# A change to a kernel

A Trainium2 kernel in Tile. Each change is traced through the code before it is run; then its result is given, and at the end why.

## The inputs

From the reference program:

~~~python
D_MODEL = 1024
BATCH = 1
SEQ = 1024
DEPTH = 2
GRID_W = 64
CTX_LEN = 256
HEAD_DIM = 64
SWA_HEADS = 6
SWA_KV_HEADS = 2
WINDOW = 128
GLB_HEADS = 6
GLB_KV_HEADS = 2
MLA_HEADS = 4
MLA_NOPE_DIM = 64
MLA_ROPE_DIM = 32
MLA_V_DIM = 64
MLA_Q_RANK = 256
MLA_KV_RANK = 128
MIX_WIDTH = (SWA_HEADS + GLB_HEADS) * HEAD_DIM + MLA_HEADS * MLA_V_DIM
BLOCK = 128
ROPE_THETA = 10000.0
N_EXPERTS = 16
N_GROUPS = 4
EXPERTS_PER_GROUP = N_EXPERTS // N_GROUPS
TOPK_GROUPS = 1
GROUP_SCORE_TOPK = 2
TOP_K = 2
D_EXPERT = 512
D_SHARED = 512
MOE_BLOCK = 128
EPS = 1e-6
NEG_INF = -1e30
IN_SPLIT_SIZES = (SWA_HEADS * HEAD_DIM, SWA_KV_HEADS * HEAD_DIM, SWA_KV_HEADS * HEAD_DIM,
                  GLB_HEADS * HEAD_DIM, GLB_KV_HEADS * HEAD_DIM, GLB_KV_HEADS * HEAD_DIM,
                  MLA_Q_RANK, MLA_KV_RANK, MLA_ROPE_DIM)
IN_WIDTH = sum(IN_SPLIT_SIZES)
IN_SPLIT_POINTS = tuple(int(p) for p in np.cumsum(IN_SPLIT_SIZES)[:-1])
_drawn_inputs = setup_inputs
def setup_inputs(seed: int = 0) -> dict:
    key = jax.random.key(seed)
    ks = jax.random.split(key, 26)
    L, D, E = DEPTH, D_MODEL, N_EXPERTS
    def nrm(k, shape, s):
        return jax.random.normal(k, shape, jnp.float32) * s
    return {
        "x": nrm(ks[0], (BATCH, SEQ, D), 1.0),
        "c": nrm(ks[1], (BATCH, D), 1.0),
        "ctx": nrm(ks[2], (BATCH, CTX_LEN, D), 1.0),
        "c_ctx": nrm(ks[3], (D,), 1.0),
        "w_mod": nrm(ks[4], (L, D, 6 * D), 0.5 * D ** -0.5),
        "b_mod": nrm(ks[5], (L, 6 * D), 0.02),
        "norm_mix_g": 1.0 + nrm(ks[6], (L, D), 0.1),
        "norm_ffn_g": 1.0 + nrm(ks[7], (L, D), 0.1),
        "w_in": nrm(ks[8], (L, D, IN_WIDTH), D ** -0.5),
        "w_out": nrm(ks[9], (L, MIX_WIDTH, D), MIX_WIDTH ** -0.5),
        "swa_sink": nrm(ks[10], (L, SWA_HEADS), 0.5),
        "glb_q_gain": 1.0 + nrm(ks[11], (L, HEAD_DIM), 0.1),
        "glb_k_gain": 1.0 + nrm(ks[12], (L, HEAD_DIM), 0.1),
        "mla_q_gain": 1.0 + nrm(ks[13], (L, MLA_Q_RANK), 0.1),
        "mla_w_uq": nrm(ks[14], (L, MLA_Q_RANK, MLA_HEADS * (MLA_NOPE_DIM + MLA_ROPE_DIM)), MLA_Q_RANK ** -0.5),
        "mla_kv_gain": 1.0 + nrm(ks[15], (L, MLA_KV_RANK), 0.1),
        "mla_w_ukv": nrm(ks[16], (L, MLA_KV_RANK, MLA_HEADS * (MLA_NOPE_DIM + MLA_V_DIM)), MLA_KV_RANK ** -0.5),
        "router_w": nrm(ks[17], (D, E), D ** -0.5),
        "router_bias": nrm(ks[18], (E,), 0.01),
        "exp_w_gate": nrm(ks[19], (L, E, D, D_EXPERT), D ** -0.5),
        "exp_w_up": nrm(ks[20], (L, E, D, D_EXPERT), D ** -0.5),
        "exp_w_down": nrm(ks[21], (L, E, D_EXPERT, D), D_EXPERT ** -0.5),
        "shr_w_gate": nrm(ks[22], (L, D, D_SHARED), D ** -0.5),
        "shr_w_up": nrm(ks[23], (L, D, D_SHARED), D ** -0.5),
        "shr_w_down": nrm(ks[24], (L, D_SHARED, D), D_SHARED ** -0.5),
        "final_norm_g": 1.0 + nrm(ks[25], (D,), 0.1),
    }
def setup_inputs(seed=0):
    import zlib
    import numpy as np
    out = dict(_drawn_inputs(seed))
    spreads = {}
    factors = {'swa_sink': 8.0, 'glb_q_gain': 5.028, 'glb_k_gain': 6.778, 'mla_q_gain': 4.125}
    for name, (base, spread) in spreads.items():
        noise = np.random.default_rng([zlib.crc32(name.encode()), seed]).standard_normal(out[name].shape)
        drawn = base * np.exp(spread * noise) if base else spread * noise
        out[name] = __import__('jax').numpy.asarray(drawn.astype(out[name].dtype))
    for name, factor in factors.items():
        out[name] = (out[name] * factor).astype(out[name].dtype)
    return out
~~~

## The kernel

This version passes the check below. Parts that the changes do not touch are left out, as marked.

~~~python
from contextlib import ExitStack
import numpy as np
import concourse.bass as bass
import concourse.tile as tile
from concourse import mybir
F32 = mybir.dt.float32
F32R = mybir.dt.float32r
BF16 = mybir.dt.bfloat16
I32 = mybir.dt.int32
AF = mybir.ActivationFunctionType
OP = mybir.AluOpType
AX = mybir.AxisListType
# ... lines 13 to 15 left out
P = 128
D = 1024
KD = D // P
DEPTH = 2
NB = 10
NCB = 2
T = NB * P
CTX = NCB * P
E = 16
# ... lines 25 to 28 left out
GRP = ((0, 448), (448, 896), (896, 1280), (1280, 1696))
# ... lines 30 to 38 left out
WO_AT = (2, 5, 8, 11, 14, 17, 20, 23)
_CONST = (("ident", 128), ("rot", 1536), ("mask", 640),
          ("tok", NB), ("iota", E), ("key16", E), ("key4", 4), ("lev", 8), ("blk", OVF + 1), ("none", 256), ("tri", 128), ("sel", 2))
# ... lines 42 to 46 left out
def host_consts():
# ... lines 48 to 51 left out
    sel = np.zeros((128, 2))
    for j in range(4):
        sel[32 * j, 0] = 1.0
        sel[32 * j + 1, 1] = 1.0
    c["sel"] = sel
# ... lines 57 to 68 left out
    rot = []
    for d in (64, 32):
# ... lines 71 to 79 left out
        rot += [cc.reshape(128, 8, d), ss.reshape(128, 8, d)]
    c["rot"] = np.concatenate(rot, axis=2)
    return np.ascontiguousarray(
        np.concatenate([np.asarray(c[n], np.float32).reshape(128, w) for n, w in _CONST], axis=1))
class Net:
    def __init__(self, tc, I, out, dbg=None):
        self.tc, self.nc, self.I, self.out, self.dbg = tc, tc.nc, I, out, dbg or {}
        self.es = ExitStack()
    def pool(self, es, name, bufs=1, space=None, **kw):
# ... lines 89 to 92 left out
        return es.enter_context(self.tc.tile_pool(name=name, bufs=bufs, **kw))
    def t(self, pool, tag, shape, dt=F32, bufs=None):
        kw = {} if bufs is None else {"bufs": bufs}
        return pool.tile(list(shape), dt, name=tag, tag=tag, **kw)
# ... lines 97 to 111 left out
    def const(self, pool, first, last, q=None):
        a, b = COFF[first][0], COFF[last][1]
        t = self.t(pool, "c_" + first, [P, b - a])
        (q or self.nc.sync).dma_start(t[:], self.I["consts"][:, a:b])
        for n, (x, y) in COFF.items():
            if a <= x and y <= b:
                self.c[n] = t[:, x - a:y - a]
        return t
    def setup(self):
        nc, I = self.nc, self.I
        es = self.es
        self.cp = self.pool(es, "consts")
        self.dr = self.pool(es, "scratch", space=DRAM)
        self.rtp = self.pool(es, "rtp")
        self.sc = self.t(self.rtp, "sc", [P, NB, E])
        cp = self.cp
        self.c = {}
        self.const(cp, "ident", "ident")
        self.early = ExitStack()
        ep = self.pool(self.early, "early")
        tes = ExitStack()
        tp = self.pool(tes, "once")
        c2 = self.const(tp, "tri", "sel")
# ... lines 135 to 143 stand in the diff
        self.oneb = self.t(cp, "oneb", [P, P], BF16)
        nc.vector.memset(self.oneb[:], 1.0)
        self.scT = self.t(ep, "scT", [P, KD, 32])
        nc.vector.memset(self.scT[:], 0.0)
        craw = self.t(tp, "craw", [P, 2, KD])
        nc.scalar.dma_start(craw[:, 0], I["c"].rearrange("o (k p) -> p (o k)", p=P))
        nc.scalar.dma_start(craw[:, 1], I["c_ctx"].rearrange("(k p) -> p k", p=P))
        nc.scalar.activation(self.scT[:, :, 0], craw[:, 0], AF.Silu)
        nc.scalar.activation(self.scT[:, :, 1], craw[:, 1], AF.Silu)
        self.rw = self.t(cp, "rw", [P, KD, 32], F32R)
        rraw = self.t(tp, "rraw", [P, KD, E])
        nc.scalar.dma_start(rraw[:], I["router_w"].rearrange("(k p) e -> p k e", p=P))
        self.split(self.rw[:, :, 0:E], self.rw[:, :, E:2 * E], rraw[:])
        tes.close()
        self.rb = self.t(cp, "rb", [P, E])
        nc.scalar.dma_start(self.rb[:], I["router_bias"].partition_broadcast(P))
        self.mod = [[self.dr.tile([2, D], F32, name=f"mod{l}_{s}", tag=f"mod{l}_{s}") for s in range(6)]
                    for l in range(DEPTH)]
        d = lambda n, s, dt=F32: self.dr.tile(s, dt, name=n, tag=n)
        self.h2 = d("h2", [T + P, D])
        self.S = []
        for l in range(DEPTH):
            self.S.append(dict(
                q=d(f"q{l}", [2, 6, P, T]), k=d(f"k{l}", [2, 2, P, T]),
                v=d(f"v{l}", [8, P, NB, P]), mq=d(f"mq{l}", [2, 4, 96, T]), mk=d(f"mk{l}", [2, 4, 96, T]),
                x=[d(f"x{l}_{b}", [P, D], F32) for b in range(NB)],
                h2=self.h2, f=d(f"f{l}", [T + P, D]), tok=d(f"tok{l}", [NSLOT, 2], F32)))
    def mod_steps(self, pool, ps, l, c0, wtile, q):
        nc, I = self.nc, self.I
        W = MW
        st = {}
# ... lines 175 to 184 left out
        def second():
            m2, hl = ps("m2"), st["hl"]
            nc.tensor.matmul(m2[0:2, 0:W], self.sel[:], hl[:, 0], start=True, stop=False)
            nc.tensor.matmul(m2[0:2, 0:W], self.sel[:], hl[:, 1], start=False, stop=True)
            row = self.t(pool, "mrow", [2, 2, W], bufs=2)
            q.dma_start(row[:, 0], I["b_mod"][l, c0:c0 + W].partition_broadcast(2))
            seg, at = divmod(c0, D)
            if seg in (1, 4):
                g = I["norm_mix_g" if seg == 1 else "norm_ffn_g"][l, at:at + W]
# ... lines 194 to 197 left out
            q.dma_start(self.mod[l][seg][:, at:at + W], row[:, 0])
        return load, first, second
    def first_mods(self, pool, hp, ps, st, w_load, w_split):
        nc, I = self.nc, self.I
        W, n = MW, D // MW
        A, B = st["A"], st["B"] = self.t(hp, "A", [P, D]), self.t(hp, "B", [P, D])
        selb = self.t(pool, "selb", [P, 2, P], F32R)
        nc.scalar.copy(selb[:], self.sel[:].bitcast(F32)[:, :, None].to_broadcast([P, 2, P]))
        todo = [(seg, i * W) for seg in (1, 0) for i in range(n)]
        brow = self.t(pool, "brow", [34, D])
        nc.scalar.dma_start(brow[0:2], I["b_mod"][0, D:2 * D].partition_broadcast(2))
        nc.scalar.dma_start(brow[32:34], I["b_mod"][0, 0:D].partition_broadcast(2))
        grow = self.t(pool, "grow", [P, D])
        nc.scalar.dma_start(grow[:], I["norm_mix_g"][0].partition_broadcast(P))
        ld = []
        def load():
# ... lines 214 to 216 left out
            seg, at = todo[len(ld)]
            c0 = seg * D + at
# ... lines 219 to 233 left out
        for i, (seg, at) in enumerate(todo):
            r = slice(0, 2) if seg else slice(32, 34)
            nc.vector.tensor_tensor(m[r, 0:W], m[r, 0:W], brow[r, at:at + W], op=OP.add)
# ... lines 237 to 244 left out
            if at == 0:
                mt = self.t(hp, "Rr", [P, 16, 64], bufs=2)[:].rearrange("p n d -> p (n d)")
            for s, dst in ((1, A if seg else B), (0, mt)):
                dst, o = dst[:, at:at + W], m2[:, s * W:(s + 1) * W]
                if seg:
                    nc.vector.scalar_tensor_tensor(dst, o, 1.0, grow[:, at:at + W], op0=OP.add, op1=OP.mult)
                else:
                    nc.scalar.copy(dst, o)
            if at + W == D:
                nc.gpsimd.dma_start(self.mod[0][seg][0:1, :], mt[0:1, :])
            if i == 6:
                w_split(0)
    def mrow(self, pool, tag, l, seg, s, bufs=1):
        t = self.t(pool, tag, [P, D], bufs=bufs)
        self.nc.scalar.dma_start(t[:], self.mod[l][seg][s, :].partition_broadcast(P))
        return t
    def norm_r(self, pool, x, h):
        ss = self.t(pool, "ss", [P, 1], bufs=2)
        self.nc.scalar.activation(h[:], x, AF.Square, accum_out=ss[:])
        return self.rinv(pool, ss[:], D)
    def norm_mod(self, x, r, A, B, h):
        nc = self.nc
        nc.vector.scalar_tensor_tensor(h[:], x, r[:], A, op0=OP.mult, op1=OP.mult)
        nc.vector.tensor_tensor(h[:], h[:], B, op=OP.add)
    def transp8(self, hT, h, ps):
        nc = self.nc
        for g in range(2):
            tp = ps(self, "tp", [P, 4, P])
            for j in range(4):
# ... lines 274 to 287 stand in the diff
        pool = self.pool(self.pre_es, "pre", side="right")
        last = l == DEPTH - 1
        rows = {"gate": self.mod[l][5][0 if last else 1, :]}
        if last:
            rows["fg"] = self.I["final_norm_g"]
        else:
            rows["A"], rows["B"] = (self.mod[l + 1][seg][1, :] for seg in (1, 0))
        for b in (NCB, NCB + 1) if last else (0,):
            t = self.pre[b] = self.t(pool, f"x{b}", [P, D])
            nc.sync.dma_start(t[:], self.S[l]["x"][b])
        for n, r in rows.items():
            t = self.pre[n] = self.t(pool, n, [P, D])
            nc.sync.dma_start(t[:], r.partition_broadcast(P))
    def rope(self, out, src, C, Sg, tmp, n, nf):
        nc = self.nc
        d = 4 * nf
        cb = C.rearrange("p (o d) -> p o d", o=1).to_broadcast([P, n, d])
        s5 = src.rearrange("p n (h a f) -> p n h a f", h=2, a=2)
        t5 = tmp.rearrange("p n (h a f) -> p n h a f", h=2, a=2)
        g5 = Sg.rearrange("p (o h a f) -> p o h a f", o=1, h=2, a=2)
        for a in range(2):
            nc.vector.tensor_tensor(t5[:, :, :, a], s5[:, :, :, 1 - a],
                                    g5[:, :, :, a].to_broadcast([P, n, 2, nf]), op=OP.mult)
        nc.vector.tensor_tensor(out, src, cb, op=OP.mult)
        nc.vector.tensor_tensor(out, out, tmp, op=OP.add)
    def qkv(self, l):
        es = ExitStack()
        with es:
            self.projections(l, es)
    def projections(self, l, es):
        nc, I, tc = self.nc, self.I, self.tc
        S = self.S[l]
        pp = self.pool(es, "qkvp", space=PSUM)
        PSB = {"tp": 2, "qkv": 4, "aux": 2}
        ps = lambda s, tag, shape: s.t(pp, tag, shape, bufs=PSB[tag])
        wp = self.pool(es, "qkvw")
        rp = self.pool(es, "qkvr")
        hp = self.pool(es, "qkvh")
# ... lines 326 to 339 stand in the diff
                t = slot(i, F32)
                g, kh = divmod(i, 2)
                a, b = GRP[g]
                nc.sync.dma_start(view(t, i), I["w_in"][l, kh * 512:(kh + 1) * 512, a:b].rearrange(
                    "(k p) n -> p k n", p=P))
            else:
                t = [self.t(hp, "VS", [P, 1024], bufs=2)[:, 0:768], self.t(hp, "sT", [P, 1024], bufs=2)[:, 0:512]]
                nc.sync.dma_start(t[0].rearrange("p (k n) -> p k n", k=2),
                                  I["mla_w_uq"][l].rearrange("(k p) n -> p k n", p=P))
                nc.sync.dma_start(t[1], I["mla_w_ukv"][l])
            raw.append(t)
        def w_split(n):
            while len(split) < min(n + 1, NW):
                i = len(split)
                split.append(i)
                w = 4 * (GRP[i // 2][1] - GRP[i // 2][0]) if i < 8 else 1280
                hi = self.t(wq if i else wp, f"wh{i}", [P, w], F32R)
                lo = slot((i - 1) % 9, F32R)
                wh[i], wl[i] = view(hi, i), view(lo, i)
                if i < 8:
                    self.split(wh[i], wl[i], view(raw[i], i))
                else:
                    for t, a, b in zip(raw[i], (0, 768), (768, 1280)):
                        self.split(wh[i][:, a:b], wl[i][:, a:b], t)
        def mla_w():
            return [(t[:, 0:768].rearrange("p (k n) -> p k n", k=2), t[:, 768:1280]) for t in (wh[8], wl[8])]
        if l == 0:
            mes = ExitStack()
            with mes, tc.manual_schedule(engines={ET.PE, ET.Activation, ET.DVE, ET.Pool}):
                self.first_mods(self.pool(mes, "modw0"), hp, psm, st, w_load, w_split)
        wq = self.pool(es, "qkvx")
        def fetch(b):
            lat = b >= NCB
            s = 0 if lat else 1
            if l and b == 0:
                st.update(self.pre)
            if b == NCB:
                if l:
                    st["gate"] = self.mrow(hp, "gate", l - 1, 5, s)
                st["A"] = self.mrow(hp, "A", l, 1, s)
                st["B"] = self.mrow(hp, "B", l, 0, s)
            if l == 0:
                x = self.t(hp, "x", [P, D], bufs=1)
# ... lines 383 to 390 stand in the diff
        nc.scalar.dma_start(gq[:, 0], I["glb_q_gain"][l].partition_broadcast(P))
        nc.scalar.dma_start(gq[:, 1], I["glb_k_gain"][l].partition_broadcast(P))
        nc.vector.tensor_scalar(gq[:, 0], gq[:, 0], 0.125, None, op0=OP.mult)
        gm = self.t(hp, "gm", [P, 384])
        nc.scalar.dma_start(gm[:, 0:256], I["mla_q_gain"][l].partition_broadcast(P))
        nc.scalar.dma_start(gm[:, 256:384], I["mla_kv_gain"][l].partition_broadcast(P))
        def fronts(b, f):
            x, A, B = f[0], f[-2], f[-1]
            d = {}
            def one():
                if l:
                    (nc.gpsimd if b else nc.vector).tensor_tensor(f[1][:], f[1][:], f[2][:], op=OP.mult)
            def two():
                if l:
                    nc.vector.tensor_tensor(x[:], x[:], f[1][:], op=OP.add)
                    if b >= NCB:
                        nc.sync.dma_start(S["x"][b], x[:])
                d["h"] = f[1] if l else self.t(hp, "h", [P, D], bufs=1)
                d["r"] = self.norm_r(hp, x[:], d["h"])
            def three():
                self.norm_mod(x[:], d["r"], A[:], B[:], d["h"])
            hT = [None, None]
# ... lines 413 to 420 left out
        def product(b, g, hT, half, pt=None):
            kv_only = l == DEPTH - 1 and b < NCB
            a = (384, 0, 128, 256)[g] if kv_only else 0
            c = (448, 192, 384, 416)[g] if kv_only else GRP[g][1] - GRP[g][0]
# ... lines 425 to 432 left out
        if l == 0:
            wt = lambda: self.t(rp, "wmod", [P, KD // 2, MW], bufs=3)
            n = 6 * D // MW
            mods = [self.mod_steps(hp, psm, i // n, i % n * MW, wt, nc.sync) for i in range(2 * D // MW, 2 * n)]
        nmods = len(mods)
        done = {"load": 0, "first": 0}
        def ahead(n):
            while done["load"] < min(n, 2 * nmods):
                mods[done["load"] // 2][0](done["load"] % 2)
                done["load"] += 1
        def mod_slot():
            i = done["first"]
            if i > nmods or not nmods:
                return
            ahead(2 * i + 3)
            if i:
                mods[i - 1][2]()
            if i < nmods:
                mods[i][1]()
            ahead(2 * i + 5)
            done["first"] += 1
        with tc.manual_schedule(engines={ET.PE, ET.Activation, ET.DVE, ET.Pool}):
            hT, fr = fronts(0, first)
# ... lines 456 to 462 stand in the diff
                if b + 1 < NB:
                    hT2, fr = fronts(b + 1, nxt)
                for i in range(8):
                    g, half = divmod(i, 2)
                    if b == 0:
                        w_split(i + 3)
                    if new:
                        if half:
                            product(b, g, hT, 1, pt)
                        else:
                            pt = product(b, g, hT, 0)
                    if b and not half:
                        mod_slot()
                    if i >= 6 and b + 1 < NB:
                        fr[i - 3]()
                    if old:
                        for f in old["late"][i]:
                            f()
                    if new and half:
                        new["ev"][g](pt)
                    if i in (0, 2, 4) and b + 1 < NB:
                        fr[i // 2]()
                    if i == 5 and new:
                        new["rope"]()
                if b + 1 < NB:
                    hT = hT2
                if b + 2 < NB:
                    nxt = fetch(b + 2)
            while nmods and done["first"] <= nmods:
                mod_slot()
    def block_qkv(self, hp, ps, l, b, mla_w, gq, gm):
        nc, S = self.nc, self.S[l]
        lat = b >= NCB
        kv_only = l == DEPTH - 1 and not lat
        j = b - NCB
        blk = slice(b * P, (b + 1) * P)
        Rr = self.t(hp, "Rr", [P, 16, 64], bufs=2)
        VS = self.t(hp, "VS", [P, 8, 2, 64], F32R, bufs=2)
        v3 = lambda p, a, n: p[:, a:a + 64 * n].rearrange("p (n d) -> p n d", d=64)
        g0 = 14 if kv_only else 8
        ng = 16 - g0
        lo = 256 if kv_only else 0
        k0 = lo // P
# ... lines 506 to 512 stand in the diff
        def evA(p):
            if not kv_only:
                nc.scalar.mul(Rr[:, 0:6], v3(p, 0, 6), 0.125)
            nc.scalar.copy(Rr[:, 6:7], v3(p, 384, 1))
        def evB(p):
            nc.scalar.copy(Rr[:, 7:8], v3(p, 0, 1))
            if not kv_only:
                nc.scalar.copy(Rr[:, 8:12], v3(p, 192, 4))
            self.split(VS[:, 0:2, 0], VS[:, 0:2, 1], v3(p, 64, 2))
        def evC(p):
            if not kv_only:
                nc.scalar.copy(Rr[:, 12:16], v3(p, 0, 4))
            else:
                nc.scalar.copy(Rr[:, 14:16], v3(p, 128, 2))
            self.split(VS[:, 2:4, 0], VS[:, 2:4, 1], v3(p, 256, 2))
        def evD(p):
            lt = d["lt"] = self.t(hp, "lt", [P, 384])
            kr = d["kr"] = self.t(hp, "kr", [P, 3, 32], bufs=1)
            s2 = self.t(hp, "s2", [P, 2], bufs=2)
            nc.scalar.activation(lt[:, 256:384], p[:, 256:384], AF.Square, scale=128.0 ** -0.5, accum_out=s2[:, 1:2])
            if not kv_only:
                nc.scalar.activation(lt[:, 0:256], p[:, 0:256], AF.Square, scale=0.0625, accum_out=s2[:, 0:1])
            nc.scalar.copy(kr[:, 0:1], p[:, 384:416].rearrange("p (o d) -> p o d", o=1))
            z = k0 // 2
            r2 = self.rinv(hp, s2[:, z:2], 1, 2 - z, "r2")
            nc.vector.scalar_tensor_tensor(lt[:, 256:384], p[:, 256:384], r2[:, 1 - z:2 - z], gm[:, 256:384],
                                           op0=OP.mult, op1=OP.mult)
            if not kv_only:
                nc.vector.scalar_tensor_tensor(lt[:, 0:256], p[:, 0:256], r2[:, 0:1], gm[:, 0:256],
                                               op0=OP.mult, op1=OP.mult)
        def rope_swa():
            if lat:
                q0 = 6 if kv_only else 0
# ... lines 546 to 553 stand in the diff
                    s4 = s64.rearrange("p (h a f) -> p h a f", h=2, a=2)
                    o4 = gt[:, qk, 1].rearrange("p (h a f) -> p h a f", h=2, a=2)
                    for a in range(2):
                        nc.gpsimd.tensor_tensor(o4[:, :, a], s4[:, :, a], gsw[:, :, 1 - a], op=OP.mult)
        def glb1():
            Rt = d["Rt"] = tmp()
            nc.scalar.activation(Rt[:, g0:16], Rr[:, g0:16], AF.Square)
            sg = self.t(hp, "sg", [P, 8], bufs=2)
# ... lines 562 to 568 stand in the diff
                self.rope(kr[:, 1:2], kr[:, 0:1], c32,
                          s32, kr[:, 2:3], 1, 8)
                kro = kr[:, 1:2]
            MK = d["MK"] = self.t(hp, "MK", [P, 4, 96], bufs=1)
            nc.gpsimd.tensor_copy(MK[:, :, 64:96], kro.to_broadcast([P, 4, 32]))
            rgb = rg[:, 0:ng, None].to_broadcast([P, ng, 64])
            nc.vector.tensor_tensor(Rr[:, g0:16], Rr[:, g0:16], rgb, op=OP.mult)
            if lat:
                self.rope(Rr[:, 8:14], Rr[:, 8:14], gt[:, 0, 0], gt[:, 0, 1], Rt[:, 8:14], 6, 16)
                self.rope(Rr[:, 14:16], Rr[:, 14:16], gt[:, 1, 0], gt[:, 1, 1], Rt[:, 14:16], 2, 16)
            else:
                gb = lambda i, n: gq[:, i].rearrange("p (o d) -> p o d", o=1).to_broadcast([P, n, 64])
                if not kv_only:
                    nc.vector.tensor_tensor(Rr[:, 8:14], Rr[:, 8:14], gb(0, 6), op=OP.mult)
                nc.vector.tensor_tensor(Rr[:, 14:16], Rr[:, 14:16], gb(1, 2), op=OP.mult)
        def latT():
            lt = d["lt"]
            t = d["latT"] = self.t(hp, "sT", [P, 2, 4, P], F32R, bufs=2)
            tp = ps(self, "aux", [P, 4, P])
            for k in range(k0, 3):
                nc.tensor.transpose(tp[:, k], lt[:, k * P:(k + 1) * P], self.ident)
            self.split(t[:, 0, k0:3], t[:, 1, k0:3], tp[:, k0:3])
        def mla():
# ... lines 592 to 599 stand in the diff
                pq3 = pq[:, 0:384].rearrange("p (n d) -> p n d", d=96)
            pk = ps(self, "aux", [P, 512])
            self.mm3(pk[:], latT[:, 0, 2], latT[:, 1, 2], kvh, kvl, True, True)
            pk3 = pk[:].rearrange("p (n d) -> p n d", d=128)
            if not kv_only:
                if lat:
                    qr = self.t(hp, "qr", [P, 2, 4, 32], bufs=1)
                    nc.scalar.mul(qr[:, 0], pq3[:, :, 64:96], MLA_SCALE)
                    nc.scalar.mul(MQ[:, :, 0:64], pq3[:, :, 0:64], MLA_SCALE)
                    self.rope(MQ[:, :, 64:96], qr[:, 0], c32,
                              s32, qr[:, 1], 4, 8)
                else:
                    nc.scalar.mul(MQ[:], pq3, MLA_SCALE)
            nc.scalar.copy(MK[:, :, 0:64], pk3[:, :, 0:64])
            self.split(VS[:, 4:8, 0], VS[:, 4:8, 1], pk3[:, :, 64:128])
            nc.sync.dma_start(S["v"][:, :, b, :].rearrange("h p d -> p h d"),
                              VS[:].rearrange("p h s d -> p h (s d)").bitcast(F32))
        def spill(dst, n, r, srcs):
            HT = self.t(hp, "sT", [P, 2, 4, P], F32R, bufs=2)[0:r]
            tp = ps(self, "aux", [P, 4, P])
            for a, src in enumerate(srcs):
                nc.tensor.transpose(tp[0:r, a], src, self.ident)
# ... lines 622 to 630 left out
        def mq():
            if not kv_only:
                spill(S["mq"][:, :, :, blk], 4, 96, [d["MQ"][:, a] for a in range(4)])
# ... lines 634 to 636 left out
                "late": ((glb1,), (latT, glb2), (mla,), (lambda: q(0),), (mk,), (lambda: q(1),), (mq,), (k,))}
    def attention(self, l, yT, kq, wo_load, wo_split):
        nc, I = self.nc, self.I
        S = self.S[l]
        es = ExitStack()
        with es:
            self.kq = kq
            ap = self.pool(es, "att")
            pp = self.pool(es, "attp", space=PSUM)
            sk = self.t(ap, "sink", [P, 2, 6])
            nc.gpsimd.dma_start(sk[:, 0], I["swa_sink"][l].partition_broadcast(P))
            nc.vector.tensor_scalar(sk[:, 1], sk[:, 0], -1.0, None, op0=OP.mult)
            self.const(ap, "mask", "mask", nc.gpsimd)
            self.prods = []
            units = [(h, r) for h in range(16) for r in [(2, 6), (6, 10)]]
            loaded = {}
            def load(h):
                if h < 16 and h not in loaded:
                    loaded[h] = self.load_head(ap, l, h, loaded.get(h - 1))
            pend = []
            no = lambda: None
            with self.tc.manual_schedule(engines={ET.PE, ET.Activation, ET.DVE, ET.Pool}):
                todo = []
                lag = []
                if l < DEPTH - 1:
                    L = self.load_ctx(ap, l, 0, nc.gpsimd)
                    py = {}
                    for h in range(16):
                        g = min(h // 6, 2)
                        if h in (0, 6):
                            nxt = self.load_ctx(ap, l, g + 1)
                        if h == 12:
                            load(0)
                        q, kt = self.ctx_head(ap, pp, yT, h, L, sk, py)
                        if pend:
                            pend.pop(0)()
                        q["sl"]()
                        if h > 1:
                            k = todo.pop(0)
                            k["t"]()
                            k["pv"]()
                            k["split"]()
                        q["exp"]()
                        pend.append(q["norm"])
                        todo.append(kt)
                        if h in (5, 11):
                            L = nxt
                else:
                    loaded[0] = self.load_head(ap, l, 0, None, nc.gpsimd)
                for n in range(len(units) + 3):
                    qs = []
                    if n < len(units):
                        h, r = units[n]
                        load(h + 1)
                        Pd = {}
                        qs = [self.softmax(ap, pp, l, h, qb, loaded[h], Pd, sk) for qb in range(*r)]
                    parts = len(qs) or 1
                    done = 0
                    LAG = 3 if n < len(units) and units[n][0] < 6 else 2
                    for i in range(parts):
                        if i == min(LAG, parts - 1) and n >= 1:
                            left = todo[done:]
                            todo = left + lag
                            done = 0
                            lag = []
                        q = qs[i] if qs else None
                        k = len(todo) - done
                        m = -(-k // (parts + LAG - i)) if i >= LAG else -(-k // (LAG - i))
                        if not qs:
                            m = k
                        self.tick(q, pend, todo[done:done + m])
                        done += m
                    todo = todo[done:]
                    if n < len(units):
                        lag = self.pv(ap, pp, yT, h, r, loaded[h], Pd)
                    if n == len(units) - 1:
                        for k in range(4):
                            for j in range(2):
                                f = wo_split(k, j)
                                at = WO_AT[2 * k + j]
                                (todo if at < len(todo) else lag).insert(
                                    at if at < len(todo) else at - len(todo), dict(t=no, split=f, pv=no))
                    if n in (15, 17, 19, 21):
                        wo_load((n - 15) // 2)
                    if l == 0 and n in (14, 16, 18):
                        t = (self.h2, self.S[0]["f"], self.S[1]["f"])[(n - 14) // 2]
                        nc.scalar.dma_start(
                            t[T:T + P, :].rearrange("p (a d) -> p a d", d=CTX),
                            self.c["mask"][:, 0:CTX].rearrange("p (o d) -> p o d", o=1).to_broadcast([P, D // CTX, CTX]))
# ... lines 726 to 750 left out
    def load_head(self, ap, l, h, old, q=None):
        nc, S = self.nc, self.S[l]
        L = dict(old) if old else {}
        dma = (q or nc.sync).dma_start
        cut = (0, 7 * P, T) if q else (0, T)
        a0 = CTX if l == DEPTH - 1 else 0
        if h < 12:
            g = h // 6
            kv = (h % 6) // 3
            if h % 3 == 0:
                L["K"] = self.t(self.kq, "K", [P, 2, T], F32R, bufs=2)
                L["V"] = self.t(ap, "V", [P, NB, P], F32R, bufs=2)
            Q = L["Q"] = self.t(self.kq, "Q", [P, 2, T], F32R, bufs=2)
            for a, b in zip(cut, cut[1:]):
                if a:
                    dma = nc.sync.dma_start
                if h % 3 == 0:
                    K, V = L["K"], L["V"]
                    r = slice(64 * kv, 64 * kv + 64)
                    dma(K[0:64, 0, a:b].bitcast(F32), S["k"][0, g, r, a:b])
                    dma(K[64:128, 0, a:b].bitcast(F32), S["k"][0, g, r, a:b])
                    dma(K[0:64, 1, a:b].bitcast(F32), S["k"][1, g, r, a:b])
                u = slice(64 * (h % 2), 64 * (h % 2) + 64)
                aq = max(a, a0)
                for z in range(2):
                    dma(Q[64 * z:64 * z + 64, 0, aq:b].bitcast(F32), S["q"][z, h // 2, u, aq:b])
                if h % 3 == 0:
                    dma(V[:, a // P:b // P].bitcast(F32), S["v"][2 * g + kv, :, a // P:b // P])
        else:
            m = h - 12
            K = self.t(self.kq, "K", [P, 2, T], F32R, bufs=2)
            Q = self.t(self.kq, "Q", [P, 2, T], F32R, bufs=2)
            a = CTX if l == DEPTH - 1 else 0
            for z in range(2):
                nc.sync.dma_start(K[0:96, z].bitcast(F32), S["mk"][z, m])
                nc.sync.dma_start(Q[0:96, z, a:].bitcast(F32), S["mq"][z, m, :, a:])
            V = self.t(ap, "V", [P, NB, P], F32R, bufs=2)
            nc.sync.dma_start(V[:].bitcast(F32), S["v"][4 + m])
            L = {"K": K, "Q": Q, "V": V}
        return L
    def load_ctx(self, ap, l, g, q=None):
        nc, S = self.nc, self.S[l]
        dma = (q or nc.sync).dma_start
        flat = lambda t: t[:].rearrange("p a b -> p (a b)")
        K = flat(self.t(self.kq, "K", [P, 2, T], F32R, bufs=2))
        Q = flat(self.t(self.kq, "Q", [P, 2, T], F32R, bufs=2))
        V = flat(self.t(ap, "V", [P, NB, P], F32R, bufs=2))
        t = slice(0, CTX)
        if g < 2:
            nk = 2
            K = K[:, 0:4 * CTX].rearrange("p (v z t) -> p v z t", v=2, z=2)
            Q = Q[:, 0:6 * CTX].rearrange("p (h t) -> p h t", t=CTX)
            ks = [S["k"][z, g, :, t].rearrange("(v d) t -> d v t", v=2) for z in range(2)]
            dma(K[0:64, :, 0].bitcast(F32), ks[0])
            dma(K[64:128, :, 0].bitcast(F32), ks[0])
            dma(K[0:64, :, 1].bitcast(F32), ks[1])
            for z in range(2):
                dma(Q[64 * z:64 * z + 64].bitcast(F32),
                    S["q"][z, 3 * g:3 * g + 3, :, t].rearrange("h (u d) t -> d (h u) t", u=2))
        else:
            nk = 4
            K = K[:, 0:8 * CTX].rearrange("p (v z t) -> p v z t", v=4, z=2)
            Q = Q[:, 0:8 * CTX].rearrange("p (v z t) -> p v z t", v=4, z=2)
            for z in range(2):
                dma(K[0:96, :, z].bitcast(F32), S["mk"][z, :, :, t].rearrange("h p t -> p h t"))
                dma(Q[0:96, :, z].bitcast(F32), S["mq"][z, :, :, t].rearrange("h p t -> p h t"))
        V = V[:, 0:nk * CTX].rearrange("p (v b d) -> p v b d", v=nk, b=NCB)
        dma(V.bitcast(F32), S["v"][2 * g:2 * g + nk, :, 0:NCB].rearrange("v p b d -> p v b d"))
        return K, Q, V
    def ctx_head(self, ap, pp, yT, h, L, sk, py):
        nc = self.nc
        K, Q, V = L
# ... lines 823 to 884 left out
    def softmax(self, ap, pp, l, h, qb, L, Pd, sk):
        nc = self.nc
        K, Q = L["K"], L["Q"]
# ... lines 888 to 965 left out
    def pv(self, ap, pp, yT, h, r, L, Pd):
        nc = self.nc
        V = L["V"]
# ... lines 969 to 971 left out
        tiles = [(kb, q0, q1) for kb in range(NCB)]
# ... lines 973 to 979 left out
        st = {}
# ... lines 981 to 1016 left out
    def wout_load(self, l, pool, kq):
        raw = [self.t(pool, f"wo{i}", [P, D]) for i in range(KD)]
# ... lines 1019 to 1023 left out
        def split(k, j):
# ... lines 1025 to 1027 left out
            def f():
                lo = self.t(pool, f"wo{(i - 1) % (KD + 1)}", [P, D], F32R)
                h = hi[k][:, j, 0:D]
# ... lines 1031 to 1036 left out
    def wout(self, l, yT, w):
        nc, I = self.nc, self.I
        S = self.S[l]
# ... lines 1040 to 1042 left out
        with es:
# ... lines 1044 to 1048 left out
            for s in ((0,) if last else (1, 0)):
                rows[s] = [self.mrow(rp, n, l, seg, s, bufs=2 - last) for n, seg in (("gate", 2), ("A", 4), ("B", 3))]
            def fetch(b):
                x = self.t(rp, "x", [P, D], bufs=3)
                if l == 0:
                    src = I["x"][0, (b - NCB) * P:(b - NCB + 1) * P] if b >= NCB else I["ctx"][0, b * P:(b + 1) * P]
                else:
                    src = S["x"][b]
                nc.sync.dma_start(x[:], src)
                yh = self.t(rp, "yh", [P, 2, KD, P], F32R, bufs=2)
                self.split(yh[:, 0], yh[:, 1], yT[:, :, b * P:(b + 1) * P])
                return x, yh
            def product(f, n, gate):
# ... lines 1062 to 1067 left out
                def add():
                    g = self.t(rp, "g", [P, 512], bufs=2)
                    nc.vector.tensor_tensor(g[:], o[:], gate[:, c], op=OP.mult)
                    nc.gpsimd.tensor_tensor(x[:, c], x[:, c], g[:], op=OP.add)
                return add
            def norm(b, x, A, B):
                nc.gpsimd.dma_start(S["x"][b], x[:])
                h = self.t(rp, "h", [P, D], bufs=2)
                self.norm_mod(x[:], self.norm_r(rp, x[:], h), A[:], B[:], h)
# ... lines 1077 to 1097 left out
            with self.tc.manual_schedule(engines={ET.PE, ET.Activation, ET.DVE, ET.Pool}):
                f = fetch(b0)
                h = hT = None
                for b in range(b0, NB + 2):
                    if b < NB:
                        gate, A, B = rows[0 if b >= NCB else 1]
                        add0 = product(f, 0, gate)
# ... lines 1105 to 1111 left out
                    if b < NB:
                        add1 = product(f, 1, gate)
                        x = f[0]
                        if b + 1 < NB:
                            f = fetch(b + 1)
# ... lines 1117 to 1119 left out
                    if b < NB:
                        add1()
                        h = norm(b, x, A, B)
# ... lines 1123 to 1125 left out
    def route(self, l, rt, ps):
        nc = self.nc
        S = self.S[l]
        V, G = nc.vector, nc.gpsimd
# ... lines 1130 to 1179 left out
        A = self.t(rt, "A", [P, nb, E], BF16)
        tt(A[:], oh[0][:], oh[1][:], op=OP.add)
        yield
        p1 = ps(self, "tp", [P, nb, E])
        nc.tensor.matmul(p1[:], self.trib[:], A[:], start=True, stop=True)
        p2 = ps(self, "tp", [P, nb, E])
        nc.tensor.matmul(p2[:], self.oneb[:], A[:], start=True, stop=True)
# ... lines 1187 to 1237 left out
        slot = self.t(rt, "slot", [P, nb, 2], I32)
# ... lines 1239 to 1259 left out
    def cell(self, wp, n, dt=F32R):
        return self.t(wp, f"c{n}", [P, 1024], dt)
# ... lines 1262 to 1293 left out
    def y_out(self, hp, l, o, idx, w):
        y = self.t(hp, "y", [P, D], bufs=2)
# ... lines 1296 to 1300 left out
    def moe(self, l):
        nc, I, tc = self.nc, self.I, self.tc
        S = self.S[l]
# ... lines 1304 to 1306 left out
        with es:
            pp = self.pool(es, "moep", space=PSUM)
            wp = self.pool(es, "moew")
# ... lines 1310 to 1314 left out
            def fetch(src=None, idx=None, hr=None):
                hr = hr or self.t(hp, "hr", [P, D], bufs=2)
                if idx is None:
                    nc.sync.dma_start(hr[:], src)
                else:
                    nc.gpsimd.indirect_dma_start(out=hr[:], out_offset=None, in_=S["h2"][:, :],
                                                 in_offset=bass.IndirectOffsetOnAxis(ap=idx, axis=0))
                return hr
# ... lines 1323 to 1348 left out
            def top_up():
                while todo and len(raws) < RAWS and len(free) > 2:
                    kind, e, i, u = x = todo.pop(0)
                    n = free.pop(0)
                    raws.append((x, n, self.cell(wp, n, F32)))
                    self.load_half(raws[-1][2], kind, i, u, shr if e < 0 else srcs[e])
            def piece(n=1):
                for _ in range(n):
                    if raws and len(free) > 1:
                        x, c, r = raws.pop(0)
                        held[x] = [free.pop(0), free.pop(0)]
                        hi, lo = W[x] = [self.cell(wp, m) for m in held[x]]
# ... lines 1361 to 1373 left out
            def sh_out(b, o, n):
                c = slice(n * 512, n * 512 + 512)
                if n == 0:
                    sh[0] = self.t(hp, "y", [P, D], bufs=2)
# ... lines 1378 to 1381 left out
            with tc.manual_schedule(engines={ET.PE, ET.Activation, ET.DVE, ET.Pool}):
                routing = self.route(l, rt, ps)
                blocks = list(range(b0, NB))
                hr = {b0: fetch(S["h2"][b0 * P:(b0 + 1) * P, :])}
# ... lines 1386 to 1390 left out
                for b in blocks + [NB]:
                    if b < NB:
                        if b + 1 < NB:
                            hr[b + 1] = fetch(S["h2"][(b + 1) * P:(b + 2) * P, :])
# ... lines 1395 to 1424 left out
                    if b == NB - 1:
                        hr = [fetch(idx=self.gidx[:, i:i + 1]) for i in range(2)]
                rt_es.close()
                def ahead():
                    cells = [free.pop(0) for _ in OV]
                    raw = [self.cell(wp, c, F32) for c in cells]
# ... lines 1431 to 1433 left out
                    hr = fetch(idx=self.gidx[:, 2 * E:2 * E + 1])
                    self.prefetch(l)
                    return raw, [c for c in range(CELLS) if c not in cells], hr
                first = self.routed(l, hp, ps, two, outp, fetch, hidden, both, hr, piece, release, ahead, gus, ds_)
            nov = nc.values_load(self.flag[0:1, E:E + 1], min_val=0, max_val=OVF,
                                 skip_runtime_bounds_check_because="bounded by the number of assignments")
            with tc.For_i(0, nov, 1) as i:
                self.overflow(l, hp, wp, i, *first, fetch, both, two, outp, ps)
    def routed(self, l, hp, ps, two, outp, fetch, hidden, both, hr, piece, release, ahead, gus, ds_):
        nc, tc = self.nc, self.tc
        S = self.S[l]
# ... lines 1445 to 1450 left out
        for e in range(E + 1):
# ... lines 1452 to 1455 left out
            if more:
                hr = [fetch(idx=self.gidx[:, 2 * e + 2 + i:2 * e + 3 + i]) for i in range(2)]
# ... lines 1458 to 1521 left out
        nc, I = self.nc, self.I
# ... lines 1523 to 1527 left out
    def overflow(self, l, hp, wp, i, raw, cells, hr, fetch, both, two, outp, ps):
# ... lines 1529 to 1535 left out
        fetch(idx=ge[:, 1:2], hr=hr)
# ... lines 1537 to 1539 left out
        for n, x in enumerate(OV):
            w[x] = hi, lo = [self.cell(wp, c) for c in cells[2 * n:2 * n + 2]]
# ... lines 1542 to 1551 left out
    def final(self):
        nc, I = self.nc, self.I
        es = ExitStack()
        with es:
            fp = self.pool(es, "fin")
            gate, fg = self.pre["gate"], self.pre["fg"]
            for b in range(NCB, NB):
                x, y = self.gather(fp, DEPTH - 1, b, 4)
                nc.gpsimd.tensor_tensor(y[:], y[:], gate[:], op=OP.mult)
                nc.vector.tensor_tensor(x[:], x[:], y[:], op=OP.add)
                o = self.t(fp, "o", [P, D], bufs=2)
                ss = self.t(fp, "ss", [P, 1], bufs=2)
                nc.scalar.activation(o[:], x[:], AF.Square, accum_out=ss[:])
                r = self.rinv(fp, ss[:], D)
# ... lines 1566 to 1603 left out
def kernel(**inputs):
# ... lines 1605 to 1607 left out
    arrays, I = {}, {}
    for name in _INS + ["consts"]:
        a = host_consts() if name == "consts" else np.ascontiguousarray(inputs[name])
        arrays[f"in_{name}_dram"] = a
        I[name] = nc.dram_tensor(f"in_{name}_dram", a.shape, mybir.dt.from_np(a.dtype), kind="ExternalInput").ap()
    out = nc.dram_tensor("out_0_dram", (1, 1024, D), F32, kind="ExternalOutput").ap()
# ... lines 1614 to 1617 left out
~~~

## The check

Each version is built for the chip and then run in the instruction-level simulator with its race detector on. The run must end, and the outputs must be finite and agree with the reference within bounds. A version can fail by a data race, a semaphore race, a deadlock, NaN or inf, wrong values, a read of memory that it has not written, or a refusal by the build. The simulator fills memory that was never written with NaN and refuses most reads of bytes that still belong to an earlier tile. Tile gives a tile its slot at its first write; tiles of one tag take their slots in the order in which the code first writes them, while other ready work may be reordered; a deadlock over slots is found when the kernel is built. The race detector takes semaphore waits and drains, with what follows from them, as order. Queue order serves between TensorE's matmuls and transposes, except in the row-tile case below; on another engine it does not order a compute instruction's write after an earlier compute instruction's read, whatever the distance. It also counts as data races, when nothing orders them, two engines on one PSUM bank and 32-partition quadrant, reads included; two matmuls from different row tiles of one tiling mode into one bank and quadrant; and two Pool instructions in which different Q7 cores both read or both write the same 16 partitions, the cores being counted from each operand's start partition. A wait on an engine's compute instruction covers its earlier compute instructions. Most reads of SBUF or PSUM bytes last written under another tensor's name are refused, padding included.

## Change 1, to the kernel above

~~~diff
--- before.py
+++ after.py
@@ -135,9 +135,7 @@
         self.ident = self.c["ident"]
         self.mhalf = self.t(cp, "mhalf", [P, 1])
         nc.vector.memset(self.mhalf[:], -0.5)
-        self.mone = self.t(cp, "mone", [P, 1])
-        nc.vector.memset(self.mone[:], -1.0)
-        self.sel = self.t(cp, "selr", [P, 2], F32R)
+        self.sel = self.t(ep, "selr", [P, 2], F32R)
         nc.scalar.copy(self.sel[:], c2[:, 128:130])
         self.trib = self.t(cp, "trib", [P, P], BF16)
         nc.scalar.copy(self.trib[:], c2[:, 0:128])
@@ -274,14 +272,14 @@
                 k = 4 * g + j
                 nc.tensor.transpose(tp[:, j], h[:, k * P:(k + 1) * P], self.ident)
             self.split(hT[:, 0, 4 * g:4 * g + 4], hT[:, 1, 4 * g:4 * g + 4], tp[:])
-    def gather(self, pool, l, b, bufs=1):
-        nc, S = self.nc, self.S[l]
+    def gather(self, pool, l, b, bufs=1, q=None):
+        S, q = self.S[l], q or self.nc.sync
         x = self.pre.get(b)
         if not x:
             x = self.t(pool, "x", [P, D], bufs=bufs)
-            nc.sync.dma_start(x[:], S["x"][b])
-        y = self.t(pool, "y", [P, D], bufs=bufs)
-        nc.sync.dma_start(y[:], S["f"][b * P:(b + 1) * P, :])
+            q.dma_start(x[:], S["x"][b])
+        y = self.t(pool, "y", [P, D], bufs=max(bufs, 2))
+        q.dma_start(y[:], S["f"][b * P:(b + 1) * P, :])
         return x, y
     def prefetch(self, l):
         nc = self.nc
@@ -326,14 +324,14 @@
         psm = lambda tag: self.t(pp, {"m1": "tp", "m2": "aux"}[tag], [P, 512], bufs=2)
         st = {}
         wh, wl, raw, split = {}, {}, [], []
-        WSL = 4 * 448
         def view(t, i):
             if i < 8:
                 w = GRP[i // 2][1] - GRP[i // 2][0]
                 return t[:, 0:4 * w].rearrange("p (k n) -> p k n", k=4)
             return t[:, 0:1280]
         def slot(n, dt):
-            return self.t(wq if n in (6, 7) else wp, f"ws{n}", [P, WSL], dt)
+            w = max(GRP[i // 2][1] - GRP[i // 2][0] for i in (n % 8, min(n + 1, 7) % 8))
+            return self.t(wq if n in (6, 7) else wp, f"ws{n}", [P, 4 * w], dt)
         def w_load():
             i = len(raw)
             if i < 8:
@@ -383,8 +381,9 @@
                 src = I["x"][0, (b - NCB) * P:(b - NCB + 1) * P] if lat else I["ctx"][0, b * P:(b + 1) * P]
                 nc.scalar.dma_start(x[:], src)
                 return x, st["A"], st["B"]
-            return (*self.gather(hp, l - 1, b), st["gate"], st["A"], st["B"])
+            return (*self.gather(hp, l - 1, b, q=nc.scalar if b == 1 else nc.sync), st["gate"], st["A"], st["B"])
         first = fetch(0)
+        nxt = fetch(1) if l else None
         while len(raw) < NW:
             w_load()
         gq = self.t(hp, "gq", [P, 2, 64])
@@ -456,7 +455,7 @@
             for i, f in enumerate(fr):
                 f()
                 w_split(i - 1)
-            nxt = fetch(1)
+            nxt = nxt or fetch(1)
             old = new = None
             for b in range(NB + 1):
                 old, new = new, self.block_qkv(hp, ps, l, b, mla_w, gq, gm) if b < NB else None
@@ -506,7 +505,7 @@
         d = {}
         tmp = lambda: self.t(hp, "Rt", [P, 16, 64], bufs=1)
         if lat:
-            rot = self.t(hp, "rot", [P, 192], bufs=2)
+            rot = self.t(hp, "rot", [P, 192], bufs=2 - l)
             at = COFF["rot"][0] + 192 * j
             nc.scalar.dma_start(rot[:], self.I["consts"][:, at:at + 192])
             c64, s64, c32, s32 = rot[:, 0:64], rot[:, 64:128], rot[:, 128:160], rot[:, 160:192]
@@ -546,8 +545,8 @@
                 self.rope(Rr[:, q0:8], Rr[:, q0:8], c64,
                           s64, tmp()[:, q0:8], 8 - q0, 16)
         def tables():
-            gt = d["gt"] = self.t(hp, "gt", [P, 2, 2, 64], bufs=1)
             if lat:
+                gt = d["gt"] = self.t(hp, "gt", [P, 2, 2, 64], bufs=1)
                 for qk in range(2):
                     gsw = gq[:, qk].rearrange("p (h a f) -> p h a f", h=2, a=2)
                     nc.gpsimd.tensor_tensor(gt[:, qk, 0], c64, gq[:, qk], op=OP.mult)
@@ -562,7 +561,7 @@
             nc.vector.tensor_reduce(sg[:, 0:ng], Rt[:, g0:16], axis=AX.X, op=OP.add)
             d["rg"] = self.rinv(hp, sg[:, 0:ng], 64, ng, "rg")
         def glb2():
-            Rt, rg, gt = d["Rt"], d["rg"], d["gt"]
+            Rt, rg, gt = d["Rt"], d["rg"], d.get("gt")
             kr = d["kr"]
             kro = kr[:, 0:1]
             if lat:
@@ -592,8 +591,8 @@
             latT = d["latT"]
             (uqh, kvh), (uql, kvl) = mla_w()
             MK = d["MK"]
-            MQ = d["MQ"] = self.t(hp, "MQ", [P, 4, 96], bufs=1)
             if not kv_only:
+                MQ = d["MQ"] = self.t(hp, "MQ", [P, 4, 96], bufs=1)
                 pq = ps(self, "aux", [P, 512])
                 for k in range(2):
                     self.mm3(pq[:, 0:384], latT[:, 0, k], latT[:, 1, k], uqh[:, k], uql[:, k], k == 0, k == 1)
~~~

### Trace

1. Hunks in order.
- H1: drops `mone` and its memset; `selr` [P,2] moves from pool `cp` to `ep` ("early").
- H2: `gather` takes a queue `q`; tag "y" gets `max(bufs, 2)` slots.
- H3: weight slots `ws{n}` shrink from 1792 columns to `4 * w`.
- H4: block 1's gather goes on `nc.scalar`; for l=1 `fetch(1)` moves ahead of the `w_load` loop.
- H5: `nxt = nxt or fetch(1)`.
- H6: tag "rot" gets `2 - l` slots.
- H7, H8: `gt` allocated only if `lat`; `d.get("gt")`.
- H9: `MQ` allocated only if not `kv_only`.

2. H1, `mone`. No printed line reads `self.mone`; `rinv` is left out. The removed memset was a VectorE write to its own tile, so no printed wait goes with it.

3. H1, `sel`. Readers: the two matmuls in `mod_steps.second` and the `selb` copy in `first_mods`. Both sit under `if l == 0`, where `mods` is built for both layers (`range(2 * D // MW, 2 * n)`), and `while nmods and done["first"] <= nmods` drains them before `projections` returns. `scT`, the Silu of the conditioning, lives in the same pool `ep`; its readers and the close of `self.early` are left out. The tile is written by `nc.scalar.copy(self.sel[:], c2[:, 128:130])` under its own name before any read.

4. H3, widths. GRP widths are 448, 448, 384, 416, so chunk i needs 1792 (i=0..3), 1536 (4,5), 1664 (6,7), and 1280 for i=8. Tag `ws{n}` holds raw chunk n (`slot(i, F32)`) and the lo part of chunk n+1 (`slot((i - 1) % 9, F32R)`).
- n=0,1,2: 1792; needs 1792 twice.
- n=3: i in (3,4), max(448,384) gives 1792; raw 1792, lo 1536.
- n=4: (4,5) gives 1536; raw 1536, lo 1536.
- n=5: (5,6) gives 1664; raw 1536, lo 1664.
- n=6: (6,7) gives 1664; both 1664.
- n=7: (7,7) gives 1664; raw 1664, lo of chunk 8 is 1280.
- n=8: reached by i=0, since (-1) % 9 = 8; (0,7) gives 1792; lo of chunk 0 needs 1792.
Every `view` fits, and both calls for one tag give one shape.

5. H2, H4: block 1 in layer 1. `prefetch(0)` has `last` false, so `self.pre` holds x for b=0 only, plus gate, A, B. `fetch(0)` takes x from `pre`, allocates y0 in slot 0 and runs `st.update(self.pre)`. `fetch(1)` has b≠NCB (2), so it keeps the same context rows; both blocks are context, so the values match the old placement. x1 is the first tile of tag "x" in `hp` (bufs 1), y1 takes y slot 1. Neither DMA needs a release, so neither blocks the Activation queue on a slot. With one y slot, y1 would have needed y0's release; `max(bufs, 2)` removes that. A plain DMA from ScalarE is legal HWDGE.

6. Are the DRAM sources of block 1 written before the earlier read? `S[0]["x"][1]` is written in `wout(0).norm`; `S[0]["f"]` rows 128:256 in `moe(0)`, whose writes are left out. Both phases are traced before `projections(1)`. The Trainium skill, "DMA: Bandwidth & Descriptors", states that a shared queue does not order two DMAs and only the completion semaphore does. So leaving `nc.sync` drops no order that counted; `f` and `x` are tiles of DRAM pool `dr`, and the read gets its wait from the tile dependency. `projections(1)` does not write `S[0]`.

7. Rotation of x and y, l=1. y doubles as h (`d["h"] = f[1]`). `fetch(b+2)` is traced at the end of trip b. Trip 0 runs `fronts(1)`: `fr[0..2]` at i=0,2,4 read x1, `fr[3..4]` at i=6,7. Then `fetch(2)`: x2 needs x1's release, whose readers are all traced earlier; y2 takes y0's slot, read only before the loop. Trip 4: `fetch(6)` after `fronts(5)`. Trip 7: `fetch(9)`, the last. All releases point backward. In `final`, bufs=4 gives max(4,2)=4, unchanged. For l=0, `nxt` is None and `fetch(1)` stays where it was.

8. H6, `rot` with one slot at l=1. Can the second load block its own release? `block_qkv(b)` is called at the top of trip b and traces `nc.scalar.dma_start(rot[:], ...)` at once. Trip 2: rot(2) takes the only slot. Trip 3: rot(3) is traced at the top, before `old["late"]` of block 2. Readers of rot(2) still to come in trip 3: `glb2` at i=1 (`self.rope(kr..., c32, s32, ...)`) and `mla` at i=2 (`self.rope(MQ[:, :, 64:96], qr[:, 0], c32, s32, ...)`), since `lat` and not `kv_only`. So rot(3) gets its slot only after the VectorE rope in `mla(2)`.

9. What does that rope depend on? `qr[:, 0]` comes from `nc.scalar.mul(qr[:, 0], pq3[:, :, 64:96], MLA_SCALE)`, on Activation. `glb2` also needs `rg`, which follows `nc.scalar.activation(Rt[:, g0:16], ..., AF.Square)` in `glb1` at i=0, though only the c32 rope reads rot. The `qr` multiply is traced after the rot(3) DMA, on the same engine. The loop is inside `tc.manual_schedule(engines={ET.PE, ET.Activation, ET.DVE, ET.Pool})`, which names Activation as ordered by hand. The Trainium skill, "PSUM — Partial Sum Buffer", gives the ScalarE queue as strict FIFO, and a DMA's wait is taken on the issuing sequencer before dispatch. Cycle: rot(3) DMA → release of rot(2) → rope in `mla(2)` → `scalar.mul(qr)` → queued behind the rot(3) DMA. With two slots rot(3) needs only the release of rot(1), absent, and rot(4) needs rot(2), finished in trip 3. For l=0, `2 - l` = 2, unchanged.

10. Does the cycle survive if the DMA itself may be deferred? The first readers of rot(3) are `new["rope"]()` at i=5 and `tables`, whose call site is left out. If `tables(3)` is traced at i=5, after `mla(2)` at i=2, only the Activation position of the DMA forms the cycle. Whether `manual_schedule` pins DMA triggers issued from Activation, the printed lines do not say. Evidence in the code: x, y, which are one-slot tiles, are fetched at the end of the trip, after their readers; `mrow` at b=NCB loads new tags on scalar without any prior holder for l=1; H4 places block 1 on scalar precisely where no slot wait exists. No printed one-slot scalar load precedes its predecessor's readers except this one. The printed lines show the DMA on a listed engine, ahead of the instruction that frees its slot.

11. H7–H9. `gt` is read only under `if lat:` in `glb2`; `d.get` returns None for blocks 0,1 and is unused. `MQ` is used only under `if not kv_only`, and `mq` reads `d["MQ"]` under the same guard. Only never-written tiles vanish.

12. Space, l=1: y adds 4096 bytes per partition; slots 4–7 save (256+128+128+128)·4 = 2560, rot saves 768; net +768 for these, `mone` and `selr` of H1 apart. The total cannot be formed from the printed lines; the saving on rot suggests a tight budget, so a refusal for space is possible but not shown.

13. Weighing. Steps 2–7 and 11 close on printed lines, apart from unseen users of `mone`. Step 9 gives a slot cycle in layer 1, trip 3, on the hand-ordered Activation queue, which the build would find before any simulation. It dissolves only if the DMA trigger is free to slide past `mla(2)`, in which case the version would pass; the whole diff would then be a consistent space trade. The cycle as printed ranks first: the forecast is a deadlock over the `rot` slot.

Verdict before the run: it deadlocks (chance of passing: 42 in 100).

### Result

The version deadlocked.

~~~text
DeadlockException: Deadlock detected!
Tile x_18268 (needed by I-18269, InstDMACopy from kernel.py::280) is waiting for a slot of tag 'x' (without tag= or offset=, a tile's tag is its name) of pool 'qkvh' (bufs=1); all of that tag's slots are held by x_18001.
Tile rot_18007 (needed by I-18008, InstDMACopy from kernel.py::510) is waiting for a slot of tag 'rot' (without tag= or offset=, a tile's tag is its name) of pool 'qkvh' (bufs=1); all of that tag's slots are held by rot_17796.
Tile y_18537 (needed by I-18538, InstDMACopy from kernel.py::282) is waiting for a slot of tag 'y' (without tag= or offset=, a tile's tag is its name) of pool 'qkvh' (bufs=2); all of that tag's slots are held by y_18003, y_18270.
If the tiles on a line above must be live at the same time, raise bufs= for their tag or give some of them another tag.
  line 1613, in kernel: with tile.TileContext(nc) as tc:
~~~

## Trying a fix

Step 9's cycle: rot_18007 is block 3's load, rot_17796 block 2's tile; x_18268 and y_18537 wait behind. y_18270 holds a slot although its sync DMA follows x_18268's, so sync triggers can slide. Layer 1's load belongs there; the one slot stays.

~~~diff
--- before.py
+++ after.py
@@ -508,5 +508,5 @@
             rot = self.t(hp, "rot", [P, 192], bufs=2 - l)
             at = COFF["rot"][0] + 192 * j
-            nc.scalar.dma_start(rot[:], self.I["consts"][:, at:at + 192])
+            (nc.sync if l else nc.scalar).dma_start(rot[:], self.I["consts"][:, at:at + 192])
             c64, s64, c32, s32 = rot[:, 0:64], rot[:, 64:128], rot[:, 128:160], rot[:, 160:192]
         def evA(p):
~~~

In layer 1 `rot` for block 3 can wait for the `mla` rope of block 2 while Activation goes on to the `qr` multiply. Its own first `rope_swa` read comes at i=5, after `mla` at i=2. Layer 0 keeps its queue, and no byte is added. What remains is the unseen call of `tables`, which could stall Pool earlier, and a space or other fault that the deadlock hid. A pass is likely. Chance of passing: 84 in 100.

The patched version passed the check.

The run confirms that the `nc.sync` load lets layer 1 build and pass with one `rot` slot; it does not show whether two slots would fit, and the patched version was not run on a chip. It cures the fault for the check, adds no order, keeps the change whole, and gives up only layer 1's load on Activation. Restoring `bufs=2` would also break the cycle, at 768 bytes more per partition. That `new["rope"]` is `rope_swa`, on which the try counted, stands in lines left out.

## Why change 1 failed

The rule that decides the case, from the code and the message together: a DMA issued on a hand-ordered engine holds its place in that engine's order while its tile waits for a slot. Before the change `bufs=2` protected this load, because block 3 found its second slot free, and each later block took the slot of rot(b-2), last read in trip b-1.

On a chip. The build stops while the instructions are being ordered, so no program exists and nothing reaches a chip.

The trace in hindsight. Steps 8 and 9 decided it, by the real cause. These details are false, and none touched the verdict: step 10 calls y a one-slot tile, though `max(bufs, 2)` gives it two slots and the message shows bufs=2; step 7 counts all of `fr[0..2]` as readers of x, though `one` touches only `f[1]` and `f[2]`; step 13 says that steps 2 to 7 close on printed lines apart from users of `mone`, though steps 3, 6 and 7 rest on left-out lines too. The results settle the doubt of step 10: the load issued from Activation kept its place, and the same load on `nc.sync` passed. The x and y rotation of steps 5 and 7 stands unchanged in the patched version, so those waits are no second fault. The space doubt of step 12 is settled too, since the patched version passed with the same tile sizes. Steps 2, 3, 6, 7 and 10 rested on left-out lines: users of `mone`, the close of `self.early`, the writes of `f`, what `fr` holds, and the call site of `tables`.

To carry over. When a tag's `bufs` drops inside `manual_schedule`, check whether the first write of a tile that must wait for a slot, a DMA trigger included, is traced on a listed engine ahead of an instruction on that engine which reads the slot's earlier tile or on which a reader of that tile depends.
